# HGRN2 and forgetting-attention phases: pool reuse setting, early initial state, piecewise weight split, and first attention projection moved into the last HGRN head

A Trainium2 kernel in Tile, reviewed for correctness before it was run.

## The reference

~~~python
import jax, jax.numpy as jnp
from jax import lax
import numpy as np
D_MODEL = 1024
BATCH = 1
SEQ = 1024
DEPTH = 1
CHUNK = 64
N_META = 16
Q_BLOCK = 128
D_MIX = D_MODEL
FOX_HEADS = 8
FOX_HEAD_DIM = 64
FOX_WIDTH = FOX_HEADS * FOX_HEAD_DIM
HG_HEADS = 4
HG_EXPAND = 128
HG_HEAD_V = (D_MIX - FOX_WIDTH) // HG_HEADS
HG_K = HG_HEADS * HG_EXPAND
HG_V = HG_HEADS * HG_HEAD_V
D_FF = -(-8 * D_MODEL // (3 * 256)) * 256
EPS = 1e-6
MASK_VALUE = -1e30
LOG_F_MIN = -30.0
IN_SIZES = (FOX_WIDTH, FOX_WIDTH, FOX_WIDTH, FOX_HEADS, HG_K, HG_K, HG_V, HG_V)
IN_COLS = sum(IN_SIZES)
kernel_name = "hymba_fox_hgrn2_hybrid_trunk"
def rms_norm(x, w):
    xf = x.astype(jnp.float32)
    y = xf * lax.rsqrt(jnp.mean(xf * xf, axis=-1, keepdims=True) + EPS)
    return (y * w.astype(jnp.float32)).astype(x.dtype)
def forgetting_attention(q, k, v, log_f):
    B, L, H, Dh = q.shape
    n_blk = -(-L // Q_BLOCK)
    Lp = n_blk * Q_BLOCK
    pad = Lp - L
    padf = lambda a: jnp.pad(a, [(0, 0), (0, pad)] + [(0, 0)] * (a.ndim - 2))
    q, k, v, log_f = padf(q), padf(k), padf(v), padf(log_f)
    c = jnp.cumsum(log_f, axis=1)
    cT = c.transpose(0, 2, 1)
    scale = Dh ** -0.5
    key_pos = jnp.arange(Lp)
    qb = q.reshape(B, n_blk, Q_BLOCK, H, Dh).transpose(1, 0, 2, 3, 4)
    cb = c.reshape(B, n_blk, Q_BLOCK, H).transpose(1, 0, 3, 2)
    def block(args):
        i, q_i, c_i = args
        s = jnp.einsum('bqhd,bkhd->bhqk', q_i, k, preferred_element_type=jnp.float32) * scale
        s = s + (c_i[..., :, None] - cT[:, :, None, :])
        q_pos = i * Q_BLOCK + jnp.arange(Q_BLOCK)
        s = jnp.where(key_pos[None, :] <= q_pos[:, None], s, MASK_VALUE)
        p = jax.nn.softmax(s, axis=-1)
        return jnp.einsum('bhqk,bkhd->bqhd', p.astype(v.dtype), v)
    o = lax.map(block, (jnp.arange(n_blk), qb, cb))
    return o.transpose(1, 0, 2, 3, 4).reshape(B, Lp, H, Dh)[:, :L]
def hgrn2_recurrence(q, k, v, log_f):
    B, L, H, K = q.shape
    V = v.shape[-1]
    pad = (-L) % CHUNK
    padf = lambda a: jnp.pad(a, ((0, 0), (pad, 0), (0, 0), (0, 0)))
    q, k, v, log_f = padf(q), padf(k), padf(v), padf(log_f)
    Lp = L + pad
    n = Lp // CHUNK
    to_chunks = lambda a: a.reshape(B, n, CHUNK, H, a.shape[-1]).transpose(1, 0, 3, 2, 4)
    causal = jnp.tril(jnp.ones((CHUNK, CHUNK), dtype=bool))[:, :, None]
    def step(S, inp):
        q_c, k_c, v_c, g_c = inp
        b = jnp.cumsum(g_c, axis=2)
        o_inter = jnp.einsum('bhtk,bhkv->bhtv', q_c * jnp.exp(b), S)
        rel = b[:, :, :, None, :] - b[:, :, None, :, :]
        decay = jnp.where(causal, jnp.exp(jnp.where(causal, rel, 0.0)), 0.0)
        A = jnp.einsum('bhtk,bhsk,bhtsk->bhts', q_c, k_c, decay)
        o_intra = jnp.einsum('bhts,bhsv->bhtv', A, v_c)
        b_last = b[:, :, -1]
        k_dec = k_c * jnp.exp(b_last[:, :, None, :] - b)
        S = jnp.exp(b_last)[..., None] * S + jnp.einsum('bhsk,bhsv->bhkv', k_dec, v_c)
        return S, o_inter + o_intra
    S0 = jnp.zeros((B, H, K, V), jnp.float32)
    _, o = lax.scan(step, S0, (to_chunks(q), to_chunks(k), to_chunks(v), to_chunks(log_f)))
    o = o.transpose(1, 0, 3, 2, 4).reshape(B, Lp, H, V)
    return o[:, pad:]
def setup_inputs(seed: int = 0) -> dict:
    key = jax.random.key(seed)
    ks = jax.random.split(key, 14)
    nrm = lambda k, shape, s: jax.random.normal(k, shape, jnp.float32) * s
    return {
        "x": nrm(ks[0], (BATCH, SEQ, D_MODEL), 1.0),
        "meta": nrm(ks[1], (N_META, D_MODEL), 1.0),
        "norm_mix_w": 1.0 + nrm(ks[2], (DEPTH, D_MODEL), 0.02),
        "w_in": nrm(ks[3], (DEPTH, D_MODEL, IN_COLS), D_MODEL ** -0.5),
        "fox_f_bias": 2.0 + nrm(ks[4], (DEPTH, FOX_HEADS), 0.5),
        "hgrn_lb_raw": nrm(ks[5], (DEPTH, HG_K), 1.0),
        "hgrn_norm_w": 1.0 + nrm(ks[6], (DEPTH, HG_HEAD_V), 0.02),
        "w_out": nrm(ks[7], (DEPTH, D_MIX, D_MODEL), D_MIX ** -0.5),
        "norm_ffn_w": 1.0 + nrm(ks[8], (DEPTH, D_MODEL), 0.02),
        "w_ffn_gate": nrm(ks[9], (DEPTH, D_MODEL, D_FF), D_MODEL ** -0.5),
        "w_ffn_up": nrm(ks[10], (DEPTH, D_MODEL, D_FF), D_MODEL ** -0.5),
        "w_ffn_down": nrm(ks[11], (DEPTH, D_FF, D_MODEL), D_FF ** -0.5),
        "norm_final_w": 1.0 + nrm(ks[12], (D_MODEL,), 0.02),
    }
def reference(x, meta, norm_mix_w, w_in, fox_f_bias, hgrn_lb_raw, hgrn_norm_w, w_out,
              norm_ffn_w, w_ffn_gate, w_ffn_up, w_ffn_down, norm_final_w):
    B = x.shape[0]
    h = jnp.concatenate([jnp.broadcast_to(meta[None].astype(x.dtype), (B, N_META, D_MODEL)), x], axis=1)
    L = h.shape[1]
    s_lb = jax.nn.softmax(hgrn_lb_raw.astype(jnp.float32), axis=0)
    lower_bounds = jnp.cumsum(s_lb, axis=0) - s_lb[0]
    split_at = tuple(int(v) for v in np.cumsum(IN_SIZES)[:-1])
    for l in range(DEPTH):
        u = rms_norm(h, norm_mix_w[l])
        proj = u @ w_in[l]
        fq, fk, fv, ff, hq, hf, hi, hg = jnp.split(proj, split_at, axis=-1)
        fox_log_f = jax.nn.log_sigmoid(ff.astype(jnp.float32) + fox_f_bias[l].astype(jnp.float32))
        hs = (B, L, FOX_HEADS, FOX_HEAD_DIM)
        fox_out = forgetting_attention(fq.reshape(hs), fk.reshape(hs), fv.reshape(hs), fox_log_f)
        fox_out = fox_out.reshape(B, L, FOX_WIDTH).astype(h.dtype)
        lb = lower_bounds[l]
        one_minus_f = (1.0 - lb) * jax.nn.sigmoid(-hf.astype(jnp.float32))
        log_f = jnp.maximum(jnp.log1p(-one_minus_f), LOG_F_MIN)
        k_in = -jnp.expm1(log_f)
        q_h = jax.nn.silu(hq.astype(jnp.float32)) * (HG_EXPAND ** -0.5)
        ks_ = (B, L, HG_HEADS, HG_EXPAND)
        o_h = hgrn2_recurrence(q_h.reshape(ks_), k_in.reshape(ks_),
                               hi.astype(jnp.float32).reshape(B, L, HG_HEADS, HG_HEAD_V),
                               log_f.reshape(ks_))
        o_h = rms_norm(o_h, hgrn_norm_w[l])
        hgrn_out = (o_h.reshape(B, L, HG_V) * jax.nn.silu(hg.astype(jnp.float32))).astype(h.dtype)
        mixed = jnp.concatenate([fox_out, hgrn_out], axis=-1) @ w_out[l]
        h = h + mixed
        u = rms_norm(h, norm_ffn_w[l])
        h = h + (jax.nn.silu(u @ w_ffn_gate[l]) * (u @ w_ffn_up[l])) @ w_ffn_down[l]
    return rms_norm(h, norm_final_w)[:, N_META:]
_drawn_inputs = setup_inputs
def setup_inputs(seed=0):
    import zlib
    import numpy as np
    out = dict(_drawn_inputs(seed))
    spreads = {}
    factors = {'meta': 3.198,
     'norm_mix_w': 3.728,
     'hgrn_norm_w': 6.38,
     'norm_ffn_w': 12.284,
     'norm_final_w': 8.34}
    for name, (base, spread) in spreads.items():
        noise = np.random.default_rng([zlib.crc32(name.encode()), seed]).standard_normal(out[name].shape)
        drawn = base * np.exp(spread * noise) if base else spread * noise
        out[name] = __import__('jax').numpy.asarray(drawn.astype(out[name].dtype))
    for name, factor in factors.items():
        out[name] = (out[name] * factor).astype(out[name].dtype)
    return out
~~~

## The kernel before

This version passed the check below.

Parts that the change does not touch are left out, as marked.

~~~python
from contextlib import ExitStack
import concourse.bass as bass
import concourse.tile as tile
from concourse import mybir
from concourse._compat import with_exitstack
from concourse.masks import make_identity
F32 = mybir.dt.float32
F32R = mybir.dt.float32r
I32 = mybir.dt.int32
AF = mybir.ActivationFunctionType
ALU = mybir.AluOpType
AX = mybir.AxisListType
PSUM = bass.MemoryType.PSUM
DRAM = bass.MemoryType.DRAM
P = 128
D = 1024
KT = D // P
META = 16
SEQ = 1024
L = META + SEQ
SK = L % P
U0 = P - META
UW = U0 + L
NT = SEQ // P
HEADS = 8
HD = 64
HGH = 4
DFF = 2816
FT = DFF // P
EPS = 1e-6
BIG = 1e30
ECLAMP = 2.0 ** 60
HF_MIN = -41.0
DIRECT = 0
ORDER = (0, 1, 4, 2, 5, 3, 6, 7)
XJ = 0
WO1 = (4, 5, 6, 7)
WO2 = (0, 1, 2, 3)
WTAGS = ("w_hi", "w_lo", "w_st", "w_st")
WARM = 12
LOG_F_MIN = -30.0
C_FQ, C_FK, C_FV, C_FF, C_HQ, C_HF, C_HI, C_HG = 0, 512, 1024, 1536, 1544, 2056, 2568, 3080
# ... lines 43 to 62 left out
):
    nc = tc.nc
    vec, act, pool, pe, sync = nc.vector, nc.scalar, nc.gpsimd, nc.tensor, nc.sync
    act.preload_act_table_set("natural_log_exp_and_others")
    dram = ctx.enter_context(tc.tile_pool(name="dram", bufs=1, space=DRAM))
    v_dram = dram.tile([NT + 1, P, HEADS, P], F32, name="v_dram")
    hv_dram = dram.tile([NT + 1, P, HGH * P], F32, name="hv_dram")
    nl_dram = dram.tile([HEADS, L], F32, name="nl_dram")
    mix_dram = dram.tile([KT, P, SEQ], F32, name="mix_dram")
    QN = ("A11", "A12", "A22", "S1", "S2", "S3", "S4")
    h_q = {n: [dram.tile([2, P, 512], F32, name=f"{n}_{d}") for d in range((FT // 2 + 1) // 2)] for n in QN}
    h_dram = dram.tile([NT, P, D], F32, name="h_dram")
    left = lambda name, bufs=1: tc.tile_pool(name=name, bufs=bufs, side="left")
    right = lambda name, bufs=1: tc.tile_pool(name=name, bufs=bufs, side="right")
    edge = ctx.enter_context(right("edge", 4))
    w2h_pool, norm_pool = right("w2h"), right("norm", 2)
    w2h, npool = w2h_pool.__enter__(), norm_pool.__enter__()
    xm = npool.tile([P, D], F32, name="xt", tag="xt", bufs=3)
    sync.dma_start(out=xm[:META], in_=meta)
    wb = npool.tile([P, D], F32, name="wb", bufs=1)
    sync.dma_start(out=wb, in_=norm_mix_w[0, :].partition_broadcast(P))
    const = ctx.enter_context(left("const"))
    ident = const.tile([P, P], F32, name="ident")
    make_identity(nc, ident)
    zero = const.tile([P, P], F32, name="zero")
    pool.memset(zero, 0.0)
    small = ctx.enter_context(left("small", 4))
    def rstd(ss, n, rows, width):
        v = edge.tile([P, 8], F32, name="rs_v", tag="rs_v")[:rows, :width]
        y = small.tile([P, 8], F32, name="rs_y", tag="rs_y")[:rows, :width]
        t = edge.tile([P, 8], F32, name="rs_t", tag="rs_t")[:rows, :width]
        vec.tensor_scalar(v, ss, 1.0 / n, EPS, ALU.mult, ALU.add)
        act.activation(y, v, AF.Ln)
        act.activation(y, y, AF.Exp, scale=-0.5)
        vec.tensor_mul(t, y, y)
        vec.tensor_mul(t, t, v)
        vec.tensor_scalar(t, t, -0.5, 1.5, ALU.mult, ALU.add)
        vec.tensor_mul(y, y, t)
        return y
    w1 = ctx.enter_context(left("w1", 2))
    uT_pool = left("uT")
    uT = uT_pool.__enter__()
    u = (uT.tile([P, KT, UW], F32R, name="u_hi"), uT.tile([P, KT, UW], F32R, name="u_lo"))
    psg = ctx.enter_context(tc.tile_pool(name="psg", bufs=2, space=PSUM))
    ps_pool = tc.tile_pool(name="ps", bufs=2, space=PSUM)
    ps = ps_pool.__enter__()
    def bank(tag, bufs=None):
        return (psg if tag in ("g", "o") else ps).tile([P, 512], F32, name=tag, tag=tag, **({"bufs": bufs} if bufs else {}))
    dense = lambda: bank("dense", 3)
    hold = []
    def later(ins):
        for h_ in hold:
            after(ins, h_)
        return ins
    def split(hi, lo, src, engine=None):
        later(act.copy(hi, src))
        return later((engine or vec).tensor_sub(lo, src, f32(hi)))
    def norm_transpose(u, xt, rows, wb, xn_pool, col):
        xn = xn_pool.tile([P, D], F32, name="xn", tag="xn")
        junk = xn
        ss = edge.tile([P, 1], F32, name="ss", tag="ss")
        act.activation(junk[:rows], xt[:rows], AF.Square, accum_out=ss[:rows])
        r = rstd(ss[:rows], D, rows, 1)
        vec.scalar_tensor_tensor(xn[:rows], xt[:rows], r, wb[:rows], ALU.mult, ALU.mult)
        for g in range(2):
            pt = bank("tr")
            p3 = pt.rearrange("p (k t) -> p k t", t=P)
            for k in range(4):
                pe.transpose(p3[:, k, :rows], xn[:rows, (4 * g + k) * P:(4 * g + k + 1) * P], ident[:rows, :rows])
            hi = u[0][:, 4 * g:4 * g + 4, col:col + rows]
            act.copy(hi, p3[:, :, :rows])
            vec.tensor_sub(u[1][:, 4 * g:4 * g + 4, col:col + rows], p3[:, :, :rows], f32(hi))
    def load_m(c0, wsrc, engine=None):
        st = w1.tile([P, KT, P], F32, name="w_st", tag="w_st")
        sync.dma_start(out=st, in_=wsrc.rearrange("(k p) c -> p k c", p=P)[:, :, c0:c0 + P])
        hi = w1.tile([P, KT, P], F32R, name="w_hi", tag="w_hi")
        lo = w1.tile([P, KT, P], F32R, name="w_lo", tag="w_lo")
        split(hi, lo, st, engine)
        return hi, lo
    def after(ins, other):
        tc.add_manual_dep(ins.ins, other.ins.name,
                          mybir.DependencyInfo(mybir.DependencyClass.NoSync, mybir.DependencyReason.DATA), reason="order")
    def mm3(o, ah, al, bh, bl, first=True, last=True, skip=False):
        pe.matmul(o, lhsT=ah, rhs=bh, start=first, stop=False, skip_group_check=skip)
        pe.matmul(o, lhsT=ah, rhs=bl, start=False, stop=False, skip_group_check=skip)
        pe.matmul(o, lhsT=al, rhs=bh, start=False, stop=last, skip_group_check=skip)
    def form1(u, w, c0, n):
        o = dense()
        hi, lo = w
        for k in range(KT):
            mm3(o[:, :n], hi[:, k, :], lo[:, k, :], u[0][:, k, U0 + c0:U0 + c0 + n], u[1][:, k, U0 + c0:U0 + c0 + n], k == 0, k == KT - 1)
        return o[:, :n]
    FULL = ((0, 272), (272, 384), (656, 384))
    REAL = ((META, 512), (META + 512, 512))
    def load_w2(pool_, c0, n, name, tags=("w_st",) * 4, between=None):
        full = [pool_.tile([P, KT, n], F32R, name=name + s_, bufs=1) for s_ in "hl"]
        for j in range(4):
            st = w1.tile([P, 2 * n + (0 if n == 512 else 48)], F32, name="w_st", tag=tags[j])[:, :2 * n]
            st = st.rearrange("p (k c) -> p k c", k=2)
            sync.dma_start(out=st, in_=w_in[0, j * 256:(j + 1) * 256, c0:c0 + n].rearrange("(k p) c -> p k c", p=P))
            if between:
                between(j)
            split(*(w[:, 2 * j:2 * j + 2] for w in full), st)
        return full
    def form2(w, col, c0, n, rows=P, v=u):
        o = dense()
        for k in range(KT):
            mm3(o[:rows, :n], v[0][:, k, col:col + rows], v[1][:, k, col:col + rows],
                w[0][:, k, c0:c0 + n], w[1][:, k, c0:c0 + n], k == 0, k == KT - 1)
        return o
    def meta_stack(um):
        pool.memset(f32(um), 0.0)
        for r0, s_ in zip((0, 32), u):
            pool.tensor_copy(um[:, :, r0:r0 + META], s_[:, :, U0:U0 + META])
        return um
    def meta_rows(um, dst, w, c0, n):
        o = dense()
        for k in range(KT):
            for i in range(2):
                pe.matmul(o[:48, :n], lhsT=um[:, k, :], rhs=w[i][:, k, c0:c0 + n],
                          start=k == 0 and i == 0, stop=k == KT - 1 and i == 1)
        act.copy(dst, o[:META, :n])
        vec.tensor_add(dst, dst, o[32:48, :n])
    TILES = [(NT, META, U0)] + [(t, P, U0 + META + t * P) for t in range(NT)]
    with ExitStack() as norm_ctx:
# ... lines 188 to 190 left out
        def hi_tile(slot, rows, col):
            hvt = npool.tile([P, HGH * P], F32, name="hvt", tag="hvt")
            if slot == NT:
                meta_rows(um, hvt[:rows], whi, 0, 512)
            else:
                v, col = (flips.pop(slot), 0) if slot in flips else (u, col)
                act.copy(hvt, form2(whi, col, 0, 512, rows, v))
            sync.dma_start(out=hv_dram[slot, :rows], in_=hvt[:rows])
        xts = {0: xm}
        flips = {}
        def load_x(i):
            xts[i] = npool.tile([P, D], F32, name="xt", tag="xt", bufs=3)
            sync.dma_start(out=xts[i], in_=x[0, TILES[i][0] * P:(TILES[i][0] + 1) * P, :])
        for i, (slot, rows, col) in enumerate(TILES):
            if i == 0:
                wu = bank("o", 1)
                for _ in range(WARM):
                    pe.matmul(wu[:, :P], lhsT=zero, rhs=zero, start=True, stop=True)
                whi = load_w2(w2h, C_HI, 512, "whi", WTAGS, lambda j: load_x(1) if j == XJ else None)
            else:
                if i not in xts:
# ... lines 212 to 214 left out
            if slot == NT:
                um = meta_stack(npool.tile([P, KT, P], F32R, name="um", bufs=1)[:, :, :48])
            if slot < NT and slot % 2:
                flips[slot] = [npool.tile([P, KT, P], F32R, name=n_, tag=n_) for n_ in ("uf_hi", "uf_lo")]
                for f, s_ in zip(flips[slot], u):
                    pool.tensor_copy(f[:, :, ::-1], s_[:, :, col:col + P])
            if i:
                hi_tile(*TILES[i - 1])
        hi_tile(*TILES[-1])
    fbias = const.tile([P, 32], F32, name="fbias")[:, :HEADS]
    sync.dma_start(out=fbias, in_=fox_f_bias[0, :].partition_broadcast(P))
    lbraw = const.tile([P, HGH], F32, name="lbraw")
    sync.dma_start(out=lbraw, in_=hgrn_lb_raw[0, :].rearrange("(h p) -> p h", p=P))
    hnw = const.tile([P, 1], F32, name="hnw")
    sync.dma_start(out=hnw, in_=hgrn_norm_w[0, :].rearrange("(p o) -> p o", o=1))
    lbe = const.tile([P, HGH], F32, name="lbe")
    vec.tensor_sub(lbe, lbraw, lbraw)
    act.activation(lbe, lbe, AF.Exp)
    lbs = const.tile([P, HGH], F32, name="lbs")
    vec.reciprocal(lbs, lbe)
    vec.tensor_mul(lbs, lbs, lbe)
    lb = edge.tile([P, HGH], F32, name="lb", bufs=1)
    vec.tensor_sub(lb, lbs, lbs)
    omlb = edge.tile([P, HGH], F32, name="omlb", bufs=1)
    vec.tensor_scalar(omlb, lb, -1.0, 1.0, ALU.mult, ALU.add)
    lnomlb = edge.tile([P, HGH], F32, name="lnomlb", bufs=1)
    act.activation(lnomlb, omlb, AF.Ln)
    fv_pool = left("fv", 2)
    fv = fv_pool.__enter__()
    hg_pool = right("hg", 2)
    hg = hg_pool.__enter__()
    def keep(t, pattern, base, cm):
        pool.affine_select(out=t, in_=t, pattern=pattern, compare_op=ALU.is_ge, fill=0.0, base=base, channel_multiplier=cm)
    mbase = hg.tile([P, 2, P], F32, name="mbase", bufs=1)
    pool.memset(mbase, 1.0)
    for r, (b0, cm) in enumerate(((0, 1), (127, -1))):
        mb3 = mbase[:, r, :].rearrange("p (a b) -> p a b", b=4)
        keep(mb3, [[4, 32], [1, 4]], -b0, -cm)
        keep(mb3, [[-4, 32], [0, 4]], b0, cm)
    mbase = mbase.bitcast(I32).rearrange("p r t -> p (r t)").unsqueeze(1).to_broadcast([P, 2, 256])
    mlev = {}
    for lev in (4, 8, 16):
        m = hg.tile([P, 256], F32, name=f"mlev{lev}", bufs=1)
        pool.memset(m, 1.0)
        m5 = m.rearrange("p (k r a b) -> p r k a b", k=2, r=2, b=lev)
        for r, (b0, cm) in enumerate(((0, 1), (127, -1))):
            keep(m5[:, r], [[0, 2], [-2 * lev, 64 // lev], [0, lev]], b0, cm)
            keep(m5[:, r], [[0, 2], [2 * lev, 64 // lev], [0, lev]], lev - 1 - b0, -cm)
        mlev[lev] = m.bitcast(I32).rearrange("p (a b) -> p a b", b=lev)
    reset4 = hg.tile([P, 512], F32, name="reset4", bufs=1)
    pool.memset(reset4, 1.0)
    pool.memset(reset4.rearrange("p (a b) -> p a b", b=4)[:, :, 0:1], 0.0)
    kdmT = hg.tile([P, P], F32, name="kdmT", bufs=1)
    pool.memset(kdmT, 0.0)
    def fox_v(wv, z, tiles):
        for slot, rows, col in tiles:
            if slot == NT:
                um = meta_stack(hg.tile([P, 512], F32R, name="um", tag="hX", bufs=3)[:, :KT * 48].rearrange("p (k c) -> p k c", c=48))
                oa, ob = (hg.tile([P, 512], F32, name="vm", tag=tag) for tag in ("ge", "gs"))
                meta_rows(um, oa[:rows, 0:256], wv, 0, 256)
                meta_rows(um, ob[:rows, 0:264], wv, 256, 264)
# ... lines 276 to 278 left out
            vt = fv.tile([P, HEADS, P], F32R, name="vt", tag="vt", bufs=1)
            for g, o in ((0, oa), (1, ob)):
                src = o[:rows, 0:256].rearrange("p (h d) -> p h d", d=HD)
                act.copy(vt[:rows, 4 * g:4 * g + 4, 0:HD], src)
                vec.tensor_sub(vt[:rows, 4 * g:4 * g + 4, HD:P], src, f32(vt[:rows, 4 * g:4 * g + 4, 0:HD]))
            sync.dma_start(out=v_dram[slot, :rows], in_=f32(vt[:rows]))
            vec.tensor_add(z[:rows, slot, :], ob[:rows, 256:264], fbias[:rows])
    def fox_gates(z):
        az = fv.tile([P, NT + 1, HEADS], F32, name="az", bufs=1)
        act.activation(az, z, AF.Abs)
        act.activation(az, az, AF.Exp, scale=-1.0)
        act.activation(az, az, AF.Ln, bias=1.0)
        vec.tensor_scalar(z, z, 0.0, None, ALU.min)
        vec.tensor_sub(z, z, az)
        nlT = fv.tile([HEADS, L], F32, name="nlT", tag="wvh", bufs=1)
        for (dst, slots) in ((0, (NT,)), (META, (0, 1, 2, 3)), (META + 512, (4, 5, 6, 7))):
            pt = bank("tr")
            rows = META if slots[0] == NT else P
            for j, s in enumerate(slots):
                pe.transpose(pt[:HEADS, j * P:j * P + rows], z[:rows, s, :], ident[:rows, :rows])
            act.copy(nlT[:, dst:dst + rows * len(slots)], pt[:HEADS, :rows * len(slots)])
        resetg = fv.tile([HEADS, L], F32, name="resetg", tag="wvl", bufs=1)
        pool.memset(resetg, 1.0)
        for g in range(1, 4):
            pool.memset(resetg[:, META + 256 * g:META + 256 * g + 1], 0.0)
        vec.tensor_tensor_scan(nlT, resetg, nlT, 0.0, ALU.mult, ALU.add)
        sync.dma_start(out=nl_dram, in_=nlT)
    def hgrn_proj(h):
        g = hg.tile([P, L], F32, name="hg_g", tag="hg_g")
        nk = hg.tile([P, L], F32, name="hg_n", tag="hg_n")
        pm, kdm = (hg.tile([P, META], F32, name=n_, tag=n_) for n_ in ("pm", "kdm"))
        w = load_m(C_HF + h * P, w_in[0])
        for c0, n in FULL:
            o = form1(u, w, c0, n)
            xs = hg.tile([P, 512], F32, name="gx", tag="gx", bufs=1)[:, :n]
            e = hg.tile([P, 512], F32, name="ge", tag="ge")[:, :n]
            l = hg.tile([P, 512], F32, name="gs", tag="gs")[:, :n]
            gc = g[:, c0:c0 + n]
            vec.tensor_scalar(xs, o, HF_MIN, None, ALU.max)
            act.activation(e, xs, AF.Exp, scale=-1.0)
            act.activation(l, e, AF.Ln, bias=1.0)
            act.activation(gc, e, AF.Ln, bias=1.0, scale=lb[:, h:h + 1])
            vec.tensor_sub(gc, gc, l)
            vec.tensor_scalar(gc, gc, LOG_F_MIN, None, ALU.max)
            vec.scalar_tensor_tensor(nk[:, c0:c0 + n], xs, lnomlb[:, h:h + 1], l, ALU.subtract, ALU.add)
        qs, sgs = [], []
        for (c, sc, tag, lst) in ((C_HQ, float(P) ** -0.5, "hg_q", qs), (C_HG, 1.0, "hg_s", sgs)):
            w = load_m(c + h * P, w_in[0])
            for c0, n in REAL:
                o = form1(u, w, c0, n)
                e = hg.tile([P, 512], F32, name="ge", tag="ge")
                s = hg.tile([P, 512], F32, name="gs", tag="gs")
                act.activation(e, o, AF.Exp, scale=-1.0)
                pool.tensor_scalar(e, e, ECLAMP, 0.0, ALU.min, ALU.max)
                act.activation(s, e, AF.Ln, bias=1.0)
                act.activation(s, s, AF.Exp, scale=-1.0)
                q = hg.tile([P, 512], F32, name=tag, tag=tag)
                vec.scalar_tensor_tensor(q, o, sc, s, ALU.mult, ALU.mult)
                lst.append(q)
        return g, nk, qs, sgs, pm, kdm
    def keys(out, R, lev):
        R6 = R.rearrange("p (k r t) -> p r k t", k=2, r=2)
        Z = (out if lev == 1 else out[:, :256])
        for r in range(2):
            if lev == 1:
                Zr = Z.rearrange("p (k r t) -> p r k t", k=2, r=2)[:, r]
# ... lines 345 to 347 left out
                src = R6[:, r].rearrange("p k (a s b) -> p k a s b", s=2, b=lev)[:, :, :, 0, :]
            if r:
                Zr = Zr[:, :, ::-1]
            if lev > 1:
                Zr = Zr.rearrange("p k (a s b) -> p k a s b", s=2, b=lev)[:, :, :, 0, :]
            act.activation(Zr, src, AF.Exp, scale=-1.0)
    def hgrn_compute(h, g, nk, qs, sgs, pm, kdm):
        hv = hg.tile([P, NT + 1, P], F32, name="hv", tag="hv", bufs=1)
        pool.memset(hv[:, NT, :], 0.0)
        sync.dma_start(out=hv[:META, NT, :], in_=hv_dram[NT, :META, h * P:(h + 1) * P])
        for t0 in (0, 4):
            sync.dma_start(out=hv[:, t0:t0 + 4, :], in_=hv_dram[t0:t0 + 4, :, h * P:(h + 1) * P].rearrange("t p c -> p t c"))
        vec.tensor_tensor_scan(pm, reset4[:, 1:2].to_broadcast([P, META]), g[:, :META], 0.0, ALU.mult, ALU.add)
        vec.tensor_add(kdm, pm, nk[:, :META])
        act.activation(kdm, kdm, AF.Exp, scale=-1.0, bias=pm[:, META - 1:META])
        pt = bank("tr")
        pe.transpose(pt[:META, :P], kdm, ident)
        act.copy(kdmT[:META], pt[:META, :P])
        pt = bank("tr")
        pe.matmul(pt[:, :P], lhsT=kdmT, rhs=hv[:, NT, :], start=True, stop=True)
        S = hg.tile([P, P], F32, name="S", tag="S", bufs=3)
        act.copy(S, pt[:, :P])
        for un in range(2):
            col = META + 512 * un
            gu, nu, q = g[:, col:col + 512], nk[:, col:col + 512], qs[un]
            AT = hg.tile([P, 4, P], F32, name="AT", tag="AT")
            pool.memset(AT, 0.0)
            Pt = hg.tile([P, 512], F32, name="hP", tag="hP")
            vec.tensor_tensor_scan(Pt, reset4, gu, 0.0, ALU.mult, ALU.add)
            R = hg.tile([P, 512], F32, name="hR", tag="hR")
            E = hg.tile([P, 512], F32, name="hE", tag="hE")
            X = hg.tile([P, 512], F32, name="hX", tag="hX", bufs=3)
            Y = hg.tile([P, 512], F32, name="hY", tag="hY", bufs=1)
            P3 = Pt.rearrange("p (a b) -> p a b", b=4)
            E3 = E.rearrange("p (a b) -> p a b", b=4)
            R3 = R.rearrange("p (a b) -> p a b", b=4)
            vec.tensor_sub(E3, P3, P3[:, :, 1:2].to_broadcast([P, 128, 4]))
            vec.tensor_add(R, nu, E)
            act.activation(X, E, AF.Exp)
            keys(Y, R, 1)
            vec.tensor_sub(R3, R3, E3[:, :, 3:4].to_broadcast([P, 128, 4]))
            vec.tensor_mul(X, X, q)
            gb = bank("g")
            for c in range(4):
                pe.matmul(gb[:, c * P:(c + 1) * P], lhsT=Y[:, c * P:(c + 1) * P], rhs=X[:, c * P:(c + 1) * P], start=True, stop=True)
            vec.copy_predicated(AT.rearrange("p (k r) t -> p k (r t)", r=2), mbase, gb.rearrange("p (k x) -> p k x", k=2))
            AT4 = AT.rearrange("p (k r) t -> p r k t", r=2)
            def gram(lev, X, late):
                gb = bank("g")
                for k in range(2):
                    m = pe.matmul(gb[:, k * P:(k + 1) * P], lhsT=X[:, k * P:(k + 1) * P],
                                  rhs=X[:, 256 + k * P:256 + (k + 1) * P], start=True, stop=True)
                    if k == 0:
                        after(m, late)
# ... lines 402 to 405 left out
                else:
                    for a in range(64 // lev):
                        for r, p0 in ((0, 2 * lev * a), (1, P - lev - 2 * lev * a)):
                            act.copy(AT4[p0:p0 + lev, r, :, 2 * lev * a + lev:2 * lev * (a + 1)], g4[p0:p0 + lev, r, :, lev * a:lev * (a + 1)])
            pending = None
            for lev in (4, 8, 16, 32, 64):
# ... lines 412 to 415 left out
                X = hg.tile([P, 512], F32, name="hX", tag="hX", bufs=3)
                Xq = X[:, 256:].rearrange("p (a b) -> p a b", b=lev)
                act.activation(Xq, P4[:, :, 1, :], AF.Exp)
                keys(X, R, lev)
                vec.tensor_sub(R4[:, :, 0, :], R4[:, :, 0, :], P4[:, :, 1, lev - 1:lev].to_broadcast([P, nb, lev]))
                vec.tensor_add(P4[:, :, 1, :], P4[:, :, 1, :], P4[:, :, 0, lev - 1:lev].to_broadcast([P, nb, lev]))
                late = vec.tensor_mul(Xq, Xq, q4[:, :, 1, :])
                if pending is not None:
                    gram(*pending, late)
                pending = (lev, X)
            kd = hg.tile([P, 512], F32, name="hX", tag="hX", bufs=3)
            keys(kd, R, 1)
            act.activation(Pt, Pt, AF.Exp)
            qd = hg.tile([P, 512], F32, name="hY", tag="hY", bufs=1)
            late = vec.tensor_mul(qd, Pt, q)
            gram(*pending, late)
            pt = bank("tr")
            for c in range(4):
                pe.transpose(pt[:, c * P:(c + 1) * P], kd[:, c * P:(c + 1) * P], ident)
            kdT = hg.tile([P, 512], F32, name="hE", tag="hE")
            act.copy(kdT, pt)
# ... lines 437 to 440 left out
            for c in range(4):
# ... lines 442 to 444 left out
                Sn = hg.tile([P, P], F32, name="S", tag="S", bufs=3)
                vec.scalar_tensor_tensor(Sn, S, Pt[:, c * P + P - 1:c * P + P], sb[:, c * P:(c + 1) * P], ALU.mult, ALU.add)
                S = Sn
            y = hg.tile([P, 512], F32, name="hE", tag="hE")
            ss = small.tile([P, 4], F32, name="oss", tag="oss")
# ... lines 450 to 457 left out
            zt = hg.tile([P, 512], F32, name="hX", tag="hX", bufs=3)
            vec.scalar_tensor_tensor(zt, pt, hnw[:, 0:1], sgs[un], ALU.mult, ALU.mult)
            sync.dma_start(out=mix_dram[4 + h, :, 512 * un:512 * un + 512], in_=zt)
    def fox_proj(p, fxk):
        QA, KS = [], []
        for j in range(2):
            QA.append(fxk.tile([P, SEQ], F32R, name=f"QA{j}", tag=f"QA{j}"))
            KS.append(fxk.tile([P, L + j * 96], F32R, name=f"KS{j}", tag=f"KS{j}")[:, :L])
# ... lines 466 to 483 left out
    def v_load(p, j, pool_):
        h = 2 * p + j
        vt = pool_.tile([P, NT + 1, P], F32R, name=f"v{j}", tag=f"v{j}", bufs=1)
# ... lines 487 to 491 left out
    def gate_load(p, j, pool_):
        h = 2 * p + j
        nl = pool_.tile([P, L + 16], F32, name=f"nl{j}", tag=f"nl{j}", bufs=1 if p == 0 else 2)[:, :L]
        sync.dma_start(out=nl, in_=nl_dram[h, :].partition_broadcast(P))
        tg = small.tile([P, 4], F32, name=f"tg{j}", tag=f"tg{j}", bufs=2)
        vec.tensor_scalar(tg[:, 0:4], nl[:, META + 255::256], -1.0, None, ALU.mult)
        return nl, tg
    CHUNKS = {144: (256,), 272: (272,), 400: (400,), 528: (256, 272), 656: (384, 272), 784: (384, 400), 912: (512, 400), 1040: (384, 384, 272)}
    def fox_group(p, j, g, KS, QA, vt, nl, tg, rr, t):
        QB = fx.tile([P, 256 + SK], F32R, name="QB", tag="QB")[:, :256]
# ... lines 502 to 504 left out
        rs = small.tile([P, 2], F32, name="rs", tag="rs")
        Ss = []
        for ii in range(2):
            i = 2 * g + ii
            n = META + P * (i + 1)
            dm = fx.tile([P, P + SK], F32, name="dm", tag="dm")[:, :P]
            pool.affine_select(out=dm, in_=nl[:, n - P:n], pattern=[[-1, P]], compare_op=ALU.is_ge, fill=BIG, base=0, channel_multiplier=1)
            S = fx.tile([P, L], F32, name="S_", tag="S_", bufs=4)
            mx = small.tile([P, 4], F32, name="mx", tag="mx")
# ... lines 514 to 538 left out
        def pv_pair(b):
            pt = bank("tr")
            blks = ((256, 2 * b), (0, 2 * b + 1))
            for o, blk in blks:
                for ii in range(2):
                    if blk <= 2 * g + ii:
                        c = META + blk * P
                        pe.transpose(pt[:, o + ii * P:o + (ii + 1) * P], Ss[ii][:, c:c + P], ident)
            hi = fx.tile([P, 512], F32R, name="PH", tag="PH", bufs=3)
            lo = fx.tile([P, 512], F32R, name="PL", tag="PL", bufs=3)
            s0 = 0 if b < g else P
            act.copy(hi[:, s0:], pt[:, s0:])
            last = vec.tensor_sub(lo[:, s0:], pt[:, s0:], f32(hi[:, s0:]))
            return [(blk, t[:, o:o + 256], P if blk > 2 * g else 0) for o, blk in blks for t in (hi, lo)], last
        def pv_mm(parts, _, late):
            for i, (blk, r, q0) in enumerate(parts):
                m = pe.matmul(ob[:, q0:256], lhsT=vt[:, blk, :], rhs=r[:, q0:256], start=blk == NT, stop=blk == 2 * g + 1 and i == 3)
                if i == 0 and late is not None:
                    after(m, late)
        pend = pv_meta()
# ... lines 559 to 563 left out
        tj = t[j * HD:(j + 1) * HD]
        act.copy(tj, ob[HD:P, :256])
        vec.tensor_add(tj, tj, ob[0:HD, :256])
        if g < 3:
            w = META + 256 * (g + 1)
            pool.tensor_scalar(nl[:, :w], nl[:, :w], 1.0, tg[:, g:g + 1], ALU.mult, ALU.add)
    def fox_compute(p, KS, QA, rest, vs=None, gts=None, extra=None):
        vts = [(vs or {}).get(j) or v_load(p, j, fx) for j in range(2)]
        gts = gts or [gate_load(p, j, fx) for j in range(2)]
        for g in range(4):
            mixp = fx.tile([P, 256], F32, name="mixp", tag="mixp")
            rr = small.tile([P, 2, 2], F32, name="rr", tag="rr")
            for j in range(2):
                fox_group(p, j, g, KS[j], QA[j], vts[j], *gts[j], rr, mixp)
            rw = fx.tile([P, 2, P], F32, name="rw", tag="rw", bufs=1)
            pool.tensor_copy(rw.rearrange("p i (j d) -> p (i j) d", d=HD), rr.rearrange("p i j -> p (i j)").unsqueeze(2).to_broadcast([P, 4, HD]))
            rb = bank("tr")
            for ii in range(2):
                pe.transpose(rb[:, ii * P:(ii + 1) * P], rw[:, ii, :], ident)
            vec.tensor_mul(mixp, mixp, rb[:, :256])
            sync.dma_start(out=mix_dram[p, :, 256 * g:256 * (g + 1)], in_=mixp)
# ... lines 585 to 590 left out
    z = fv.tile([P, NT + 1, HEADS], F32, name="z", bufs=1)
    vec.memset(z[:, NT, :], 0.0)
    for s in range(3):
        hgrn_compute(s, *a)
        a = hgrn_proj(s + 1)
        fox_v(wv, z, TILES[3 * s:3 * s + 3])
    fox_gates(z)
    fv_pool.__exit__(None, None, None)
    fxk0_pool = left("fxk0")
    fxk0 = fxk0_pool.__enter__()
    hgrn_compute(3, *a)
    fx0_pool = left("fx0")
    fx0 = fx0_pool.__enter__()
    vs0, gts0 = {0: v_load(0, 0, fx0)}, [gate_load(0, j, fx0) for j in range(2)]
    b = fox_proj(0, fxk0)
    hg_pool.__exit__(None, None, None)
    fx_pool, fxk1_pool = right("fx", 2), right("fxk1")
    fx, fxk1 = fx_pool.__enter__(), fxk1_pool.__enter__()
    mzs = [fx.tile([P, 256], F32R, name=f"mz{i}", bufs=1) for i in range(2)]
    for t in mzs:
        pool.memset(f32(t), 0.0)
    for s in range(3):
        fox_compute(s, *b, *((vs0, gts0) if s == 0 else ()))
        if s == 0:
            fx0_pool.__exit__(None, None, None)
        b = fox_proj(s + 1, (fxk0, fxk1)[(s + 1) % 2])
    fxk0_pool.__exit__(None, None, None)
    wos, op, wo = {}, None, None
    def load_wo(ks):
        for k in ks:
            st = w1.tile([P, D], F32, name="w_st", tag="w_st")
            sync.dma_start(out=st, in_=w_out[0, k * P:(k + 1) * P, :])
            hi = wo.tile([P, D], F32R, name=f"woh{k}")
            lo = wo.tile([P, D], F32R, name=f"wol{k}")
            act.copy(hi, st)
            for hs in (slice(0, 512), slice(512, 1024)):
                vec.tensor_sub(lo[:, hs], st[:, hs], f32(hi[:, hs]))
            wos[k] = (hi, lo)
    halves = {}
    op_pool, wo_pool = left("op", 2), left("wo")
    def out_half(ts):
        mt, mh, ml = (op.tile([P, KT, P], d, name=n_, tag=n_, bufs=1) for n_, d in (("mt", F32), ("mh", F32R), ("ml", F32R)))
        for i, t in enumerate(ts):
            a = slice(4 * i, 4 * i + 4)
            sync.dma_start(out=mt[:, a, :], in_=mix_dram[4:8, :, t * P:(t + 1) * P].rearrange("k p c -> p k c"))
            split(mh[:, a, :], ml[:, a, :], mt[:, a, :])
        for i, t in enumerate(ts):
            halves[t] = op.tile([P, D], F32, name="h2", tag="h2")
            for hs in (slice(0, 512), slice(512, 1024)):
                o = dense()
                for k in range(4):
                    j = 4 * i + k
                    mm3(o, mh[:, j, :], ml[:, j, :], wos[4 + k][0][:, hs], wos[4 + k][1][:, hs], k == 0, k == 3)
                act.copy(halves[t][:, hs], o)
    def after_group(g):
        nonlocal op, wo
# ... lines 647 to 657 left out
    def block(pool_, name):
        blocks[name] = (pool_.tile([P, 4, 512], F32R, name=f"{name}_hi"), pool_.tile([P, 4, 512], F32R, name=f"{name}_lo"))
    def put(name, t, src):
        c = slice(t * P, (t + 1) * P)
        return split(blocks[name][0][:, :, c], blocks[name][1][:, :, c], src)
    u2a_pool = right("u2a")
    u2a = u2a_pool.__enter__()
    for name in ("B11", "B21", "B22", "T2", "T3"):
        block(u2a, name)
    wb2 = op.tile([P, D], F32, name="wb2", bufs=1)
    sync.dma_start(out=wb2, in_=norm_ffn_w[0, :].partition_broadcast(P))
    def out_proj(t):
        ts_ = slice(t * P, (t + 1) * P)
        mt = op.tile([P, KT, P], F32, name="mt", tag="mt", bufs=1)
        mh = op.tile([P, KT, P], F32R, name="mh", tag="mh", bufs=1)
        ml = op.tile([P, KT, P], F32R, name="ml", tag="ml", bufs=1)
# ... lines 674 to 677 left out
        ht = op.tile([P, D], F32, name="ht", tag="ht")
# ... lines 679 to 695 left out
    def norm2_first(t, ht=None, keep_psum=False):
        if ht is None:
            ht = op.tile([P, D], F32, name="h2", tag="h2")
            sync.dma_start(out=ht, in_=h_dram[t])
        s = op.tile([P, KT, P], F32, name="sT", tag="ml" if t == 7 else "sT", bufs=1)
        junk = s.rearrange("p k c -> p (k c)")
        ss = small.tile([P, 2], F32, name="ss2", tag="ss2")
# ... lines 703 to 707 left out
        xn = op.tile([P, D], F32, name="xn", tag="h2")
# ... lines 709 to 743 left out
    def ffn_raw(m):
        sts = []
        for wsrc in (w_ffn_gate, w_ffn_up):
            st = w1.tile([P, KT, P], F32, name="w_st", tag="w_st")
            sync.dma_start(out=st, in_=ffn_src(wsrc, m))
            sts.append(st)
        return sts
    def gate_parts(hi, lo):
        return [[(hi[:, k, :], lo[:, k, :]) for k in range(j, j + 4)] for j in (0, 4)]
    def ffn_load(m):
        sts = ffn_raw(m)
        hi, lo = [w1.tile([P, KT, P], F32R, name=n_, tag=n_) for n_ in ("w_hi", "w_lo")]
        split(hi, lo, sts[0])
        return gate_parts(hi, lo), sts
    def ffn_sums(sts):
        A11, A12, A21, A22 = (t[:, j:j + 4, :].rearrange("p k c -> p (k c)") for t in sts for j in (0, 4))
        S1, S2, S3, S4 = (fw.tile([P, 512], F32, name="sS", tag="sS", bufs=4) for _ in range(4))
# ... lines 761 to 764 left out
        parts = [[fw.tile([P, 512], F32R, name=n_, tag=n_, bufs=5) for n_ in ("bh", "bl")] for _ in range(5)]
# ... lines 766 to 780 left out
    def first_product(a):
        c11 = bank("g")
        product(c11, a, "B11")
        p1 = fw.tile([P, 512], F32, name="p1", tag="p1", bufs=2)
# ... lines 785 to 788 left out
    for i, t in enumerate(ORDER):
# ... lines 790 to 799 left out
        tas[t - 4] = p_.tile([P, KT, P], F32, name=f"ta{t}", tag=tag, **({"bufs": 1} if p_ is op else {}))
# ... lines 801 to 810 left out
    spare = [op.tile([P, KT, P], F32R, name=n_, tag=n_) for n_ in ("h2", "ht")]
# ... lines 812 to 833 left out
    ps2 = ctx.enter_context(tc.tile_pool(name="ps2", bufs=5, space=PSUM))
    fw2 = ctx.enter_context(left("fw2", 2))
    def bank2():
        return ps2.tile([P, 512], F32, name="pb", tag="pb")
    def tmp(tag):
        return fw2.tile([P, 512], F32, name=tag, tag=tag)
# ... lines 840 to 887 left out
    ND = (FT // 2 + 1) // 2
    DN = [2] * (ND - 1) + [FT // 2 - 2 * (ND - 1)]
# ... lines 890 to 896 left out
    def stage_a(n, d):
        c = DN[d]
        st = fw2.tile([P, c, 512], F32, name="h_st", tag="h_st")
        sync.dma_start(out=st, in_=h_q[n][d][:c].rearrange("i p c -> p i c"))
        pool_, x_ = where(d, fw2)
        hi = pool_.tile([P, c, 512], F32R, name="h_hi", tag="h_hi" + x_)
        lo = pool_.tile([P, c, 512], F32R, name="h_lo", tag="h_lo" + x_)
        split(hi, lo, st)
        return hi, lo
    def stage_b(n, d):
        c = DN[d]
        st = slots.get((n, d))
        if st is None:
            st = w1.tile([P, c, 512], F32, name="w_st", tag="w_st")
            w_load(st, n, d)
        pool_, x_ = where(d, w1)
        hi = pool_.tile([P, c, 512], F32R, name="w_hi", tag="w_hi" + x_)
        lo = pool_.tile([P, c, 512], F32R, name="w_lo", tag="w_lo" + x_)
# ... lines 915 to 918 left out
    PROD = [("A11", "B11", pa), ("A12", "B21", pb), ("S4", "B22", pa), ("S1", "T1", pb),
# ... lines 920 to 935 left out
    AHEAD = 2
# ... lines 937 to 941 left out
    def slot(n, d, tag):
        slots[n, d] = dk.tile([P, DN[d], 512], F32, name=f"{n}_{d}", tag=f"{tag}_{d}")
# ... lines 944 to 957 left out
    us = [fw2.tile([P, 512], F32, name=f"u_{t}", tag=("u3", "c22")[t % 2]) for t in range(4)]
    rs = [None] * 8
    def rows(t, tag):
        rs[t] = dk.tile([P, D], F32, name=f"r{t}", tag=tag)
        sync.dma_start(out=rs[t], in_=h_dram[t])
    n0, n1 = slice(0, 512), slice(512, 1024)
    def add(o, x, op_=None):
        (op_ or vec.tensor_add)(o, o, x)
    def evac(p, t):
# ... lines 967 to 987 left out
    def final_half(t, n):
        y, ss = parts.get(t) or (dk.tile([P, D], F32, name="y", tag=f"B1{1 + t // 4}_{t % 4}"), small.tile([P, 2], F32, name="ss3", tag="ss3", bufs=8))
        parts[t] = (y, ss)
        i = 0 if n is n0 else 1
        junk = fw2.tile([P, 512], F32, name="junk", tag="g0")
# ... lines 993 to 1033 left out
    for j in range(len(items)):
# ... lines 1035 to 1039 left out
        if j == 29:
            wb3 = dk.tile([P, D], F32, name="wb3", tag="B11_4")
# ... lines 1042 to 1056 left out
_INS = ["x", "meta", "norm_mix_w", "w_in", "fox_f_bias", "hgrn_lb_raw", "hgrn_norm_w", "w_out",
        "norm_ffn_w", "w_ffn_gate", "w_ffn_up", "w_ffn_down", "norm_final_w"]
def kernel(**inputs):
# ... lines 1060 to 1065 left out
    for name in _INS:
        a = _np.ascontiguousarray(inputs[name])
        arrays[f"in_{name}_dram"] = a
        args.append(nc.dram_tensor(f"in_{name}_dram", a.shape, mybir.dt.from_np(a.dtype), kind="ExternalInput").ap())
    args.append(nc.dram_tensor("out_0_dram", (1, SEQ, D), F32, kind="ExternalOutput").ap())
# ... lines 1071 to 1075 left out
~~~

## The change

The change aims to remove stalls at the seams between phases. SBUF pools on both sides ask for reuse waits per tile, so a new pool need not wait for the whole of the pool whose space it takes. The meta-token state of each HGRN head is computed right after its gate projection, from a small zero-padded tile `hvm`, and handed to `hgrn_compute` as `S`. The first attention pair's loads and projections are emitted between the two units of the last HGRN head, to fill TensorE there, and weight splits on an explicitly given engine run in four pieces.

~~~diff
--- before.py
+++ after.py
@@ -71,10 +71,10 @@
     mix_dram = dram.tile([KT, P, SEQ], F32, name="mix_dram")
     QN = ("A11", "A12", "A22", "S1", "S2", "S3", "S4")
     h_q = {n: [dram.tile([2, P, 512], F32, name=f"{n}_{d}") for d in range((FT // 2 + 1) // 2)] for n in QN}
     h_dram = dram.tile([NT, P, D], F32, name="h_dram")
-    left = lambda name, bufs=1: tc.tile_pool(name=name, bufs=bufs, side="left")
-    right = lambda name, bufs=1: tc.tile_pool(name=name, bufs=bufs, side="right")
+    left = lambda name, bufs=1: tc.tile_pool(name=name, bufs=bufs, side="left", reuse_waits="tile")
+    right = lambda name, bufs=1: tc.tile_pool(name=name, bufs=bufs, side="right", reuse_waits="tile")
     edge = ctx.enter_context(right("edge", 4))
     w2h_pool, norm_pool = right("w2h"), right("norm", 2)
     w2h, npool = w2h_pool.__enter__(), norm_pool.__enter__()
     xm = npool.tile([P, D], F32, name="xt", tag="xt", bufs=3)
@@ -136,9 +136,14 @@
         st = w1.tile([P, KT, P], F32, name="w_st", tag="w_st")
         sync.dma_start(out=st, in_=wsrc.rearrange("(k p) c -> p k c", p=P)[:, :, c0:c0 + P])
         hi = w1.tile([P, KT, P], F32R, name="w_hi", tag="w_hi")
         lo = w1.tile([P, KT, P], F32R, name="w_lo", tag="w_lo")
-        split(hi, lo, st, engine)
+        if engine is None:
+            split(hi, lo, st)
+            return hi, lo
+        act.copy(hi, st)
+        for k in range(0, KT, 2):
+            engine.tensor_sub(lo[:, k:k + 2], st[:, k:k + 2], f32(hi[:, k:k + 2]))
         return hi, lo
     def after(ins, other):
         tc.add_manual_dep(ins.ins, other.ins.name,
                           mybir.DependencyInfo(mybir.DependencyClass.NoSync, mybir.DependencyReason.DATA), reason="order")
@@ -265,8 +270,10 @@
     pool.memset(reset4, 1.0)
     pool.memset(reset4.rearrange("p (a b) -> p a b", b=4)[:, :, 0:1], 0.0)
     kdmT = hg.tile([P, P], F32, name="kdmT", bufs=1)
     pool.memset(kdmT, 0.0)
+    hvm = hg.tile([P, P], F32, name="hvm", bufs=1)
+    pool.memset(hvm, 0.0)
     def fox_v(wv, z, tiles):
         for slot, rows, col in tiles:
             if slot == NT:
                 um = meta_stack(hg.tile([P, 512], F32R, name="um", tag="hX", bufs=3)[:, :KT * 48].rearrange("p (k c) -> p k c", c=48))
@@ -302,12 +309,25 @@
         for g in range(1, 4):
             pool.memset(resetg[:, META + 256 * g:META + 256 * g + 1], 0.0)
         vec.tensor_tensor_scan(nlT, resetg, nlT, 0.0, ALU.mult, ALU.add)
         sync.dma_start(out=nl_dram, in_=nlT)
+    def state_meta(h, g, nk):
+        sync.dma_start(out=hvm[:META], in_=hv_dram[NT, :META, h * P:(h + 1) * P])
+        pm, kdm = (hg.tile([P, META], F32, name=n_, tag=n_) for n_ in ("pm", "kdm"))
+        vec.tensor_tensor_scan(pm, reset4[:, 1:2].to_broadcast([P, META]), g[:, :META], 0.0, ALU.mult, ALU.add)
+        vec.tensor_add(kdm, pm, nk[:, :META])
+        act.activation(kdm, kdm, AF.Exp, scale=-1.0, bias=pm[:, META - 1:META])
+        pt = bank("tr")
+        pe.transpose(pt[:META, :P], kdm, ident)
+        act.copy(kdmT[:META], pt[:META, :P])
+        pt = bank("tr")
+        pe.matmul(pt[:, :P], lhsT=kdmT, rhs=hvm, start=True, stop=True)
+        S = hg.tile([P, P], F32, name="S", tag="S", bufs=3)
+        act.copy(S, pt[:, :P])
+        return S
     def hgrn_proj(h):
         g = hg.tile([P, L], F32, name="hg_g", tag="hg_g")
         nk = hg.tile([P, L], F32, name="hg_n", tag="hg_n")
-        pm, kdm = (hg.tile([P, META], F32, name=n_, tag=n_) for n_ in ("pm", "kdm"))
         w = load_m(C_HF + h * P, w_in[0])
         for c0, n in FULL:
             o = form1(u, w, c0, n)
             xs = hg.tile([P, 512], F32, name="gx", tag="gx", bufs=1)[:, :n]
@@ -320,8 +340,9 @@
             act.activation(gc, e, AF.Ln, bias=1.0, scale=lb[:, h:h + 1])
             vec.tensor_sub(gc, gc, l)
             vec.tensor_scalar(gc, gc, LOG_F_MIN, None, ALU.max)
             vec.scalar_tensor_tensor(nk[:, c0:c0 + n], xs, lnomlb[:, h:h + 1], l, ALU.subtract, ALU.add)
+        S = state_meta(h, g, nk)
         qs, sgs = [], []
         for (c, sc, tag, lst) in ((C_HQ, float(P) ** -0.5, "hg_q", qs), (C_HG, 1.0, "hg_s", sgs)):
             w = load_m(c + h * P, w_in[0])
             for c0, n in REAL:
@@ -334,9 +355,9 @@
                 act.activation(s, s, AF.Exp, scale=-1.0)
                 q = hg.tile([P, 512], F32, name=tag, tag=tag)
                 vec.scalar_tensor_tensor(q, o, sc, s, ALU.mult, ALU.mult)
                 lst.append(q)
-        return g, nk, qs, sgs, pm, kdm
+        return g, nk, qs, sgs, S
     def keys(out, R, lev):
         R6 = R.rearrange("p (k r t) -> p r k t", k=2, r=2)
         Z = (out if lev == 1 else out[:, :256])
         for r in range(2):
@@ -350,25 +371,15 @@
                 Zr = Zr[:, :, ::-1]
             if lev > 1:
                 Zr = Zr.rearrange("p k (a s b) -> p k a s b", s=2, b=lev)[:, :, :, 0, :]
             act.activation(Zr, src, AF.Exp, scale=-1.0)
-    def hgrn_compute(h, g, nk, qs, sgs, pm, kdm):
-        hv = hg.tile([P, NT + 1, P], F32, name="hv", tag="hv", bufs=1)
-        pool.memset(hv[:, NT, :], 0.0)
-        sync.dma_start(out=hv[:META, NT, :], in_=hv_dram[NT, :META, h * P:(h + 1) * P])
+    def hgrn_compute(h, g, nk, qs, sgs, S, between=None):
+        hv = hg.tile([P, NT, P], F32, name="hv", tag="hv", bufs=1)
         for t0 in (0, 4):
             sync.dma_start(out=hv[:, t0:t0 + 4, :], in_=hv_dram[t0:t0 + 4, :, h * P:(h + 1) * P].rearrange("t p c -> p t c"))
-        vec.tensor_tensor_scan(pm, reset4[:, 1:2].to_broadcast([P, META]), g[:, :META], 0.0, ALU.mult, ALU.add)
-        vec.tensor_add(kdm, pm, nk[:, :META])
-        act.activation(kdm, kdm, AF.Exp, scale=-1.0, bias=pm[:, META - 1:META])
-        pt = bank("tr")
-        pe.transpose(pt[:META, :P], kdm, ident)
-        act.copy(kdmT[:META], pt[:META, :P])
-        pt = bank("tr")
-        pe.matmul(pt[:, :P], lhsT=kdmT, rhs=hv[:, NT, :], start=True, stop=True)
-        S = hg.tile([P, P], F32, name="S", tag="S", bufs=3)
-        act.copy(S, pt[:, :P])
         for un in range(2):
+            if un and between:
+                between()
             col = META + 512 * un
             gu, nu, q = g[:, col:col + 512], nk[:, col:col + 512], qs[un]
             AT = hg.tile([P, 4, P], F32, name="AT", tag="AT")
             pool.memset(AT, 0.0)
@@ -597,13 +608,16 @@
     fox_gates(z)
     fv_pool.__exit__(None, None, None)
     fxk0_pool = left("fxk0")
     fxk0 = fxk0_pool.__enter__()
-    hgrn_compute(3, *a)
     fx0_pool = left("fx0")
     fx0 = fx0_pool.__enter__()
-    vs0, gts0 = {0: v_load(0, 0, fx0)}, [gate_load(0, j, fx0) for j in range(2)]
-    b = fox_proj(0, fxk0)
+    first_pair = []
+    def before_last_unit():
+        vs0, gts0 = {0: v_load(0, 0, fx0)}, [gate_load(0, j, fx0) for j in range(2)]
+        first_pair.extend((vs0, gts0, fox_proj(0, fxk0)))
+    hgrn_compute(3, *a, before_last_unit)
+    vs0, gts0, b = first_pair
     hg_pool.__exit__(None, None, None)
     fx_pool, fxk1_pool = right("fx", 2), right("fxk1")
     fx, fxk1 = fx_pool.__enter__(), fxk1_pool.__enter__()
     mzs = [fx.tile([P, 256], F32R, name=f"mz{i}", bufs=1) for i in range(2)]
~~~

## The check

The check is the build for the chip, then a run in the instruction-level simulator with its race detector on. The run must end, and the outputs must be finite and agree with the reference within bounds. The ways it can end:

A. it passes
B. a data race: two accesses to the same memory (SBUF, PSUM or DRAM) that nothing orders, a PSUM bank conflict among them
C. a semaphore race: a wait that different increments can meet, or an increment or clear that is not ordered with a wait and can change what the wait sees
D. deadlock or hang: instructions wait on each other for ever, whether the build finds the cycle, the simulator stops, or the run times out
E. NaN or inf turns up in an output or on the way
F. wrong values: finite, but they differ from the reference by more than the check allows
G. a read of memory that was never written or still holds another tile's data, or an access out of bounds
H. the build refuses the kernel: no space, an operand or instruction that the hardware rules do not allow, or a check of the builder such as low-precision accumulation
I. the chip stops the program with an error

## The review, before the run

**Pool reuse, `reuse_waits="tile"`.** This is the place that deserves the least trust. It covers every `left` and `right` pool. Several pools take over space while earlier work is still in flight: `fxk0` and `fx0` over `fv`, and `fx` and `fxk1` over `hg`. Safety needs a new tile to wait for every older tile that overlaps its bytes, including tiles from a pool two generations back. Tile derives releases from all accessors of a tile, so a narrower wait should still be complete. An unknown keyword would fail the build at once. Nothing shown contradicts the option, but nothing shown proves it either.

**`hvm`.** `pool.memset(hvm, 0.0)` writes all 128 rows once. Each head then overwrites only rows 0–15 by `sync.dma_start(out=hvm[:META], ...)`. The matmul reads all rows, and rows 16–127 stay zero. `kdmT` follows the same pattern, so there is no NaN and no stale row. The DMA for head h+1 is a write after the matmul read of head h on one tracked tile, so Tile orders it. `hv_dram[NT]` is stored by `hi_tile` before any head starts.

**`hv`.** It shrinks to `[P, NT, P]`. Both DMAs cover `t0:t0 + 4` for 0 and 4, which is all eight slots. The only shown reader of index `NT` moved to `hvm`. The chunk loop's own reads are not shown, but eight real chunks need only slots 0–7.

**`S` slots.** The tag has three buffers. Head h allocates one initial state and eight `Sn`. `state_meta(h + 1)` comes after all of `hgrn_compute(h)` in the code, so first writes follow the same order as before. Only the initial state is held across the q and gate projections. No slot waits on later code.

**`pm`, `kdm`.** They are now allocated and consumed inside `state_meta`. Their inputs `g[:, :META]` and `nk[:, :META]` come from the `FULL` loop, whose first chunk (0, 272) contains the 16 meta columns.

**PSUM.** `state_meta` takes two `tr` banks one after the other, each drained by `act.copy`. No new tag appears. Three `dense`, two `tr`, two `g` and one `o` bank make eight, as before.

**SBUF space.** `hvm` adds 512 bytes per partition to `hg`, and `hv` gives back 512 (4608 to 4096). `fx0` and `fxk0` were already open together with `hg` before the change, so the peak does not rise. The left stack order is unchanged.

**`before_last_unit`.** `hgrn_compute(3, *a, before_last_unit)` binds five values and then `between`. The callback runs once, at `un == 1`. It reads `v_dram` and `nl_dram`, both written before `fv_pool.__exit__`. `fox_proj(0, fxk0)` ran before `fx` existed in the old code too, so it cannot use `fx`. At the callback the first unit's last `gram` has been emitted, so no pending gram or open accumulation crosses it. What stays live includes `S`, `hv`, `g`, `nk`, `qs` and `sgs`, all in `hg` tags that the shown callback code does not allocate. The projections use `w1`, `dense` and `fxk0`, with no dependence on unit 1, so no slot cycle appears. The unpack `vs0, gts0, b = first_pair` matches the three items.

**`load_m` pieces.** `range(0, KT, 2)` gives four slices of two, covering k = 0..7. Each reads `hi` after `act.copy` and writes a disjoint part of `lo`, still F32R. Dropping `later` removes only NoSync scheduling edges. The data dependencies remain.

**Numerics.** Every formula is moved unchanged, so the values should match the passing version.

The remaining doubts are the pool option, and a scheduling or slot cycle through parts not shown.

Chances: A 0.78, B 0.04, C 0.01, D 0.06, E 0.01, F 0.02, G 0.03, H 0.04, I 0.01.

Forecast: A

## The result

The version passed the check. It also gave the right result on a Trainium2 chip.

## Which parts matter

Each of these was run through the same check:

- the change without its part at lines 75 to 76 (from `left = lambda name, bufs=1: tc.tile_pool(name=name, bufs=bufs, side="l`) of the kernel before: passed the check

## Why

The version passed the build and the simulator run with its race detector on, and it gave the right result on the chip. The pieces below are ordered by risk.

**Pool reuse option.** `reuse_waits="tile"` changes how a pool waits when it takes over another pool's space. Examples are `fxk0` and `fx0` after `fv`, and `fx` and `fxk1` after `hg`. The full change ran clean with it, and the change without lines 75 to 76 also passed. The other edits therefore do not need the option to pass this check, and it exposed no race in this schedule. How it builds its waits is not shown. A wait that missed one overlapping older tile could give a race or a read of another tile's bytes (not run).

**`hvm` replaces slot `NT` of `hv`.** `pool.memset(hvm, 0.0)` writes all 128 rows once, and each head's DMA writes only `hvm[:META]`, rows 0–15. The matmul `pe.matmul(pt[:, :P], lhsT=kdmT, rhs=hvm, start=True, stop=True)` contracts over 128 rows. Rows 16–127 stay zero in both `kdmT` and `hvm`. Without the memset, nothing would write those rows of `hvm`, and the matmul's read of them would be refused (not run). The tile has one buffer, so the next head's DMA must follow this head's matmul. Both touch a tracked tile, and that orders them.

**`hv` loses a slot.** `hg.tile([P, NT, P], ...)` has eight slots, and the two DMAs fill 0–3 and 4–7. The old matmul read of `hv[:, NT, :]` went with the moved code. Leaving that read behind would have indexed past the tile (not run). In space, `hv` shrinks from 4608 to 4096 bytes per partition and `hvm` takes the 512.

**Early state.** `state_meta(h, g, nk)` stands after the `FULL` loop, whose first chunk `(0, 272)` writes the 16 meta columns of `g` and `nk`. Placed before that loop it would read columns not yet written for this head (not run). Tag `S` has three buffers, and each head makes one initial state and eight `Sn`. `a = hgrn_proj(s + 1)` follows `hgrn_compute(s, *a)`, so the first writes keep their old order.

**Callback in the last head.** `if un and between:` fires once, at `un == 1`, after unit 0's last `gram(*pending, late)`. Its inputs `v_dram` and `nl_dram` are written in code before `fv_pool.__exit__`. `fx0_pool.__enter__()` now precedes `hgrn_compute(3, *a, before_last_unit)`, so the pool is open when `v_load(0, 0, fx0)` runs. `hg`, `fxk0` and `fx0` were also open together in the older version, so the peak of space does not rise. Nothing shown in the callback allocates an `hg` tag, so as far as the code is shown nothing in it waits for the slot of a tile that unit 1 still needs.

**Weight pieces.** `range(0, KT, 2)` with KT = 8 gives slices starting at 0, 2, 4 and 6, which cover `lo` exactly. A step larger than the width would leave parts of `lo` unwritten (not run). This branch no longer calls `later`. Its edges are NoSync and only steer the schedule; the reads of `hi` still depend on `act.copy(hi, st)`.

**Not settled.** Much of `fox_proj` and part of the chunk loop are left out, so their slot use is known only through the clean run. No run shows whether the change saves time, or which piece would.

## On a chip

The simulator run covers one schedule, while engine timing on a chip can differ; the result reports a right answer on Trainium2. The state matmul does not depend on PSUM history, because its only matmul has `start=True`: the Trainium skill's "PSUM — Partial Sum Buffer" says a matmul that carries the first-matmul flag clears the written bits and overwrites. How `reuse_waits="tile"` builds its waits is not shown; that they hold rests on the clean run with the race detector on and the right result on the chip.

## The review in hindsight

The forecast was right. What decided it was working each moved piece back to an ordering that already existed. The `hvm` rows were matched to the `kdmT` pattern, the eight `hv` slots to the two DMAs, the initial `S` to the same allocation order, and the callback to a point where "no pending gram or open accumulation crosses it".

The review put its least trust in `reuse_waits="tile"` and said plainly that the text neither proves nor contradicts it. The run without that part shows the rest stands without it, and the full run shows that it did no harm in this check.

One step was firmer than its evidence: "The projections use `w1`, `dense` and `fxk0`, with no dependence on unit 1". Most of `fox_proj` is left out, so this could only be inferred from its arguments and from its old place before `fx` existed. The clean run shows that no slot cycle arose; it does not show which tags the projections use.

## What to carry to other kernels

When work is moved across a phase boundary, check at least four things: its inputs are already written in code order, its pools are open, its slot tags keep their order of first writes or the new order makes no slot cycle, and no accumulation is open across it in a bank that it uses. When a zero-padded operand is filled in part, check that the padding rows were written once and that nothing later overwrites them, since the matmul reads every row. When a change adds an allocator option beside moved code, run the change without the option; here that showed the moved code passes this check by itself.
